# A change to a kernel

A Trainium2 kernel in raw Bass. Each change is traced through the code before it is run; then its result is given, and at the end why.

## The inputs

From the reference program:

~~~python
D_MODEL = 1024
BATCH = 1
SEQ = 256
DEPTH = 4
N_MIXERS = 3
CHUNK = 64
LN_EPS = 1e-5
RMS_EPS = 1e-6
L2_EPS = 1e-6
DN_ALPHA = (2 * DEPTH) ** 0.25
DN_BETA = (8 * DEPTH) ** -0.25
D_FF = ((8 * D_MODEL + 3 * 256 - 1) // (3 * 256)) * 256
GDN_DK = 128
GDN_DV = 128
GDN_HEADS = D_MODEL // GDN_DK
GDN_KEY = GDN_HEADS * GDN_DK
GDN_VAL = GDN_HEADS * GDN_DV
GDN_CONV = 4
GDN_QKV = 2 * GDN_KEY + GDN_VAL
GDN_IN = GDN_QKV + GDN_VAL + 2 * GDN_HEADS
HGRN_DK = 128
HGRN_HEADS = D_MODEL // HGRN_DK
HGRN_DV = D_MODEL // HGRN_HEADS
HGRN_IN = 4 * D_MODEL
GLA_HEADS = 4
GLA_KEY = D_MODEL // 2
GLA_DK = GLA_KEY // GLA_HEADS
GLA_VAL = D_MODEL
GLA_DV = GLA_VAL // GLA_HEADS
GLA_RANK = 16
GLA_TAU = 16.0
GLA_IN = 2 * GLA_KEY + 2 * GLA_VAL + GLA_RANK
N_GDN = (DEPTH + 2) // 3
N_HGRN = (DEPTH + 1) // 3
N_GLA = DEPTH // 3
F32 = jnp.float32
DEPTH_2 = 2
GROUP_WIDTH = D_MODEL // 4
HEAD_DIM = 64
N_HEADS_GROUP = GROUP_WIDTH // HEAD_DIM
D_MIX = 4 * GROUP_WIDTH
MOBA_TOPK = 3
def setup_inputs(seed=0):
    out = dict(first_inputs(seed))
    for name, value in second_inputs(seed + 1).items():
        if name != "x":
            out[name + "_2"] = value
    return out
def setup_inputs(seed=0):
    import zlib
    import numpy as np
    out = dict(_drawn_inputs(seed))
    spreads = {}
    factors = {'gdn_norm_w': 7.412,
     'hgrn_lb_logits': 8.0,
     'hgrn_norm_w': 8.0,
     'gla_b_gk': 6.282,
     'gla_norm_w': 8.0,
     'ssm_conv_b_2': 4.29,
     'ffn_conv_b_2': 3.595}
    for name, (base, spread) in spreads.items():
        noise = np.random.default_rng([zlib.crc32(name.encode()), seed]).standard_normal(out[name].shape)
        drawn = base * np.exp(spread * noise) if base else spread * noise
        out[name] = __import__('jax').numpy.asarray(drawn.astype(out[name].dtype))
    for name, factor in factors.items():
        out[name] = (out[name] * factor).astype(out[name].dtype)
    return out
~~~

## The kernel

This version passes the check below. Parts that the changes do not touch are left out, as marked.

~~~python
from contextlib import ExitStack
import numpy as np
import concourse.bass as bass
from concourse import mybir
F32 = mybir.dt.float32
F32R = mybir.dt.float32r
I32 = mybir.dt.int32
U32 = mybir.dt.uint32
ACT = mybir.ActivationFunctionType
ALU = mybir.AluOpType
AX = mybir.AxisListType
P = 128
T = 256
D = 1024
KT = D // P
DEPTH = 4
# ... lines 17 to 20 left out
RING = 6
HI = 3
EXTRA = HI
SLOT = 2048
HALF = 128
ALL = slice(0, T)
# ... lines 27 to 32 left out
CHUNK = 4 * P
# ... lines 34 to 56 left out
    def tick(self, *key):
        self._value()
        self.n += 1
        loop = self.book.loop
        if key:
            self.book.marks[(self.name,) + key] = (self.n, loop and loop.name)
        return self.sem, 1
    def name_also(self, *key):
        self.book.marks[(self.name,) + key] = (self.n, None)
    def at(self, *key, ago=0):
        n, name = self.book.marks[(self.name,) + key] if self.book.written else \
            self.book.marks.get((self.name,) + key, (1, None))
        if name is not None:
            stride = self.book.strides.get((name, self.name), 0)
            loop = self.book.loop
            if loop is not None and loop.name == name:
                return self.sem, (n - ago * stride) + loop.i * stride
            n += stride * (self.book.strides.get((name, "count"), 1) - 1)
        return self.sem, n
# ... lines 76 to 108 left out
    def release(self, signal, *key):
        self.book.marks[("free",) + self.where[key]] = signal.sem, signal.n
# ... lines 111 to 117 stand in the diff
        u = [(2048, 256, how, "v", 0) for how in ("tok0", "tok1")]
        u += [(2048 + 512, 256, how, "v", 1) for how in ("tok0", "tok1")]
        u += [(1024 + 256 * i, 256, "cm", "f", 2 * i) for i in range(4)]
        u += [(256 * i, 256, "cm", "qsilu", 2 * i) for i in range(4)]
        u += [(3072 + 256 * i, 256, "cm", "gate", 2 * i) for i in range(4)]
    elif kind == "gla":
# ... lines 124 to 126 left out
        u += [(256 * i, 256, "cm", "qscaled", 2 * i) for i in range(2)]
        u += [(512 + 256 * i, 256, "cm", "k", 2 * i) for i in range(2)]
        u += [(2048 + 256 * i, 256, "cm", "gate", 2 * i) for i in range(4)]
# ... lines 130 to 140 stand in the diff
PT_TILES = 9
R_MIXG, R_MIXB, R_FFNG, R_FFNB = 0, 32, 64, 96
R_RMSMIX, R_RMSFFN, R_LB, R_GDN, R_HGRN, R_GLA, R_BGK = 0, 16, 32, 64, 66, 67, 69
R_CONVB, R_SSMG, R_KVG, R_QG0, R_QG1, R_MOBAG, R_MLAG, R_HEADG, R_SSMD = 73, 81, 85, 87, 89, 91, 95, 99, 111
FFN_BIAS = (PT_FFN + 3) * P
def build(nc, A, out, book, layers=len(CHAIN)):
    book.restart()
    with ExitStack() as ctx:
# ... lines 149 to 159 left out
        ring = sb("ring", [P, RING, SLOT])
# ... lines 161 to 163 left out
        pj = sb("pj", [P, 32, T])
# ... lines 165 to 171 left out
        rows = sb("rows", [16, 6, T])
# ... lines 173 to 176 left out
        head = sb("head", [8, 8])
        lbs = sb("lbs", [P, 8, KT])
        hssm = sb("hssm", [4, 4])
# ... lines 180 to 201 left out
        at = mats[:, 8:16, :]
# ... lines 203 to 205 left out
        w_extra = over("w_extra", [P, SLOT], "pj", 16 * T)
        w_lo = over("w_lo", [P, RING, SLOT], "ring")
# ... lines 208 to 219 left out
        ct_t, yb_t = (a[:, :, :].rearrange("p (h c) n -> p h (c n)", c=2) for a in (ct, yb))
# ... lines 221 to 226 left out
        mlaw = flat(inv)[:, 2048:3328]
# ... lines 228 to 243 left out
        def ssm_decay(h):
            return dec[:, h, :] if h < 2 else flat(inv)[:, 3328 + TRI * (h - 2):3328 + TRI * (h - 1)]
# ... lines 246 to 273 left out
        w_loaded = [sem(f"w_loaded{i}") for i in range(RING)]
# ... lines 275 to 277 left out
        mla_loaded = sem("mla_loaded")
# ... lines 279 to 281 left out
        pool_setup, dve_setup, act_setup, pe_setup = map(signal, ("pool_setup", "dve_setup", "act_setup", "pe_setup"))
        pe_unit = signal("pe_unit")
        act_hi, dve_hi, dve_lo, pool_lo = map(signal, ("act_hi", "dve_hi", "dve_lo", "pool_lo"))
        act_proj, dve_conv = map(signal, ("act_proj", "dve_conv"))
        pe_gdn, act_gdn, dve_gdn, pool_gdn = map(signal, ("pe_gdn", "act_gdn", "dve_gdn", "pool_gdn"))
        pe_gla, act_gla, dve_gla, pool_gla = map(signal, ("pe_gla", "act_gla", "dve_gla", "pool_gla"))
        pe_four, act_four, dve_four, pool_four = map(signal, ("pe_four", "act_four", "dve_four", "pool_four"))
# ... lines 289 to 292 left out
        sizes, hi_by, low_share = [], [], []
        def unit_plan(size, engine, share):
            sizes.append(size)
            hi_by.append(engine)
            low_share.append(share)
        order, hi_slot, turn = [], [], 0
        for layer, (kind, _) in enumerate(CHAIN[:layers]):
            n_in, first = len(units_in(kind)), len(sizes)
            for n, (_, w, *_) in enumerate(units_in(kind)):
                unit_plan(KT * w, "act" if n < HI or kind == "four" else "dve", 2 if n >= (HI if layer else RING - 1) and kind == "gdn" else 8)
                hi_slot.append((n - 1 - turn) % HI if n else EXTRA)
            turn = kind != "four"
            for n in range(4):
                unit_plan(SLOT, "act" if turn and n == 0 else "dve", 8)
                hi_slot.append(EXTRA if turn and n == 0 else (n - turn) % HI)
# ... lines 308 to 314 left out
        for n, slot in enumerate(hi_slot):
# ... lines 316 to 320 left out
                    rank[what][n] = len(rank[what]) + 1
        def of_unit(sig, u, i=None):
            return sig.sem, u + 1 if i is None else i * RING + (u + 1)
        def high_part(u):
            return w_extra[:, 0:SLOT] if hi_slot[u] == EXTRA else w_hi[:, hi_slot[u], 0:SLOT]
        def hi_done(u, i=None):
            n = rank[hi_by[u]][u]
            return (act_hi if hi_by[u] == "act" else dve_hi).sem, n if i is None else i * RING + n
        def lo_done(u, i=None):
            return [(sig.sem, rank[what][u] if i is None else i * RING + rank[what][u])
                    for sig, what in ((dve_lo, "low"), (pool_lo, "pool")) if u in rank[what]]
# ... lines 332 to 336 left out
        def param_rows(tile, row, src, width=P, col=0):
            n = src.shape[0]
            PARAM_LOADS.append((stage[row:row + n, tile * P + col:tile * P + col + width], src))
        def tiles_of(ap):
            return ap.rearrange("a (t c) -> (a t) c", c=P)
        for l in range(2):
# ... lines 343 to 350 stand in the diff
            param_rows(PT_MISC, R_MOBAG, A["moba_qk_g_2"].rearrange("l a c -> (l a) c"), 64, 64 * half)
            d = A["ssm_d_2"].rearrange("l (a b) -> (l a) b", b=2)[:, half:half + 1].rearrange("r (b c) -> r b c", b=1)
            PARAM_LOADS.append((stage[R_SSMD:R_SSMD + 4, PT_MISC * P + 64 * half:PT_MISC * P + 64 * half + 64]
# ... lines 354 to 364 left out
        for dst, col, name in ((head, 0, "gdn_a_log"), (head, 2, "gdn_dt_bias"), (hssm, 0, "ssm_a_log_2"), (hssm, 2, "ssm_dt_bias_2")):
# ... lines 366 to 370 left out
        def _(pe):
            unit = fillers = 0
            def products(u, outs, tiles, width, moving, first=True, last=True, i=None, high_ready=None, low_ready=None):
# ... lines 374 to 377 left out
                pe.wait_ge(*hi_done(u, i))
# ... lines 379 to 396 left out
            def token_products(u, bank, t, k0, tiles, moving, c=0, width=CHUNK, first=True, last=True, i=None,
# ... lines 398 to 401 left out
                rows_of = slice(t * HALF, (t + 1) * HALF)
# ... lines 403 to 425 left out
            def half_after_norm(u, bank, t, norm, rows_banks=(None, None), left_came=False, before_last=None):
                if not left_came:
                    rows_to_channels(norm, t, 0, rows_banks[0])
                left = token_products(u, bank, t, 0, 4, (xh, xl), first=True, last=False,
# ... lines 430 to 440 left out
            def pair_after_norm(u, banks_, norm, keys, third):
# ... lines 442 to 445 left out
                for m, key in zip(half_after_norm(u, banks_[1], 1, norm, left_came=True), keys):
                    m.then_inc(*pe_unit.tick(*key))
            def token_pair(u, banks_, keys):
                for kh in range(2):
# ... lines 450 to 452 left out
                    m.then_inc(*pe_unit.tick(*keys[kh]))
            def rows_to_channels(n, t, c, bank=None):
                b = psum.claim(pe, "xT", n, t, c, bank=bank)
                pe.wait_ge(*((x_loaded, 16) if n < 0 else dve_norm.at("normed", n, t, c)))
                src = normed_rows(n)
# ... lines 458 to 468 left out
            def project(layer, kind, norm):
                nonlocal unit
                psum.next = 4
                for n, (c0, w, how, name, idx) in enumerate(units_in(kind)):
                    if how == "tok0":
# ... lines 474 to 481 left out
                        continue
                    if how == "tok1":
                        continue
                    ready = {}
                    if n == 0:
                        for t in range(2):
                            for c in range(2):
                                rows_to_channels(norm, t, c)
                        ready = all_rows(norm)
# ... lines 491 to 501 stand in the diff
                        params_to_columns()
                    if kind == "four":
# ... lines 504 to 519 left out
            def out_project(layer):
# ... lines 521 to 530 left out
                for c in range(2):
# ... lines 532 to 534 left out
                    m.then_inc(*pe_unit.tick("out", layer, c, 0))
                    unit += 1
                plain = CHAIN[layer][0] != "four"
                for t in range(2):
                    for c in range(2):
                        rows = (lambda: rows_to_channels(2 * layer, 0, 0, 4)) if plain and t and c else None
                        m = token_products(unit + c, psum.bank("out", layer, t, c), t, 4, 4, (xh, xl), first=False, before_last=rows,
                                           **ready(1, t, c))
                        m.then_inc(*(pe_unit.tick("out", layer, c, 1) if t else pe_norm.tick("out", layer, t, c)))
# ... lines 544 to 556 left out
            def last_downs(layer, ready, between=None):
                nonlocal unit
                early = layer >= DEPTH
                def rows_of(n, t, c):
# ... lines 561 to 607 left out
                    def run():
                        for t in range(2):
                            pe.wait_ge(*dve_ffn.at("hidden", layer, key, t))
                            for j in range(2):
                                m = nc.tensor.transpose(banks[6][:, j * T + t * HALF:j * T + (t + 1) * HALF],
                                                        hidt[:, t, j * P:(j + 1) * P], ident[:, :])
                        m.then_inc(*pe_ffn.tick("hidden T", layer, key))
# ... lines 615 to 833 left out
            def gla(layer, kind):
# ... lines 835 to 868 left out
                for g in range(4):
# ... lines 870 to 872 left out
                    for j in (2 * g, 2 * g + 1):
                        h, v0, v1 = j if kind == "hgrn" else j // 2, vb[:, 0, j * P:(j + 1) * P], vb[:, 1, j * P:(j + 1) * P]
                        c0, c1 = ((2 * (j % 2) + t) * HALF for t in range(2))
# ... lines 876 to 882 left out
            def four_ahead(layer, n):
                if n == 4:
                    b = psum.claim(pe, "c2", layer)
                    pe.wait_ge(*act_four.at("csq", layer))
# ... lines 887 to 894 left out
                    norm_sums(layer, 1)
                elif n == 7:
# ... lines 897 to 911 stand in the diff
                    b = psum.claim(pe, "mlaq", layer, g)
                    for j in range(2):
# ... lines 914 to 930 left out
            def rotated(layer, r):
                b = psum.claim(pe, "rot", layer, r)
                pe.wait_ge(*dve_four.at("roped in", layer, r))
                if r < 2:
                    nc.tensor.matmul(b[:, :], rot64[:, :], two(sq, r), start=True, stop=True)\
                        .then_inc(*pe_four.tick("rot", layer, r))
                else:
                    nc.tensor.matmul(b[0:96, :], rot96[0:96, 0:96], nsq(r)[0:96, :], start=True, stop=True)\
                        .then_inc(*pe_four.tick("rot", layer, r))
            def ssm_rows(layer):
                b = psum.claim(pe, "tok", layer)
                pe.wait_ge(*dve_four.at("rows", layer))
# ... lines 943 to 947 left out
                pe.wait_ge(*act_proj.at("xbc", layer, 1))
# ... lines 949 to 958 left out
            def four(layer):
# ... lines 960 to 1016 left out
                for m in (0, 1, 3, 2):
                    b = psum.claim(pe, "o2", layer, m)
                    pe.wait_ge(*act_four.at("o2", layer, m))
# ... lines 1020 to 1026 left out
            def norm_sums(layer, r):
                b = psum.claim(pe, "n2", layer, r)
                pe.wait_ge(*act_four.at("n2", layer, r))
# ... lines 1030 to 1034 left out
            pe.wait_ge(*pool_setup.at("identity"))
# ... lines 1036 to 1047 left out
        def _(sp):
            unit = 0
            def load(dst, src, i=None):
                nonlocal unit
                if unit >= RING:
                    sp.wait_ge(*of_unit(pe_unit, unit - RING, i))
                half = dst.shape[1] // 2
                for part in (slice(0, half), slice(half, 2 * half)):
                    sp.dma_start(dst[:, part], src[:, part]).then_inc(w_loaded[unit % RING], 16)
                unit += 1
# ... lines 1058 to 1063 stand in the diff
            def half_values(w, l, kh):
                src = w[l, kh * CHUNK:(kh + 1) * CHUNK, 420:2660].rearrange("(k p) (a n) -> p a k n", p=P, a=2)[:, :, :, 92:348]
                return ring[:, unit % RING, :].rearrange("p (k a n) -> p a k n", k=4, a=2), src
            def norm_rows(n):
# ... lines 1068 to 1070 left out
                for j, name in enumerate(names):
                    sp.dma_start(gain(n) if j == 0 else gb[:, 1, :], A[name][l:l + 1, :].to_broadcast([P, D])).then_inc(gb_loaded, 16)
            def small_loads():
                for dst, src in IN_LOADS:
                    sp.dma_start(dst, src, allow_slow_non_contiguous=True).then_inc(in_loaded, 16)
                sp.wait_ge(*pool_setup.at("stage"))
                for dst, src in PARAM_LOADS:
                    sp.dma_start(dst, src, allow_slow_non_contiguous=True).then_inc(param_loaded, 16)
            sp.dma_start(xt[:, :, :], A["x"][0].rearrange("(t p) n -> p t n", p=P)).then_inc(x_loaded, 16)
            for layer, (kind, l) in enumerate(CHAIN[:layers]):
                w_in, w_out = {"gdn": ("gdn_w_in", "gdn_w_out"), "hgrn": ("hgrn_w_in", "hgrn_w_out"),
                               "gla": ("gla_w_in", "gla_w_out"), "four": ("w_in_2", "w_out_2")}[kind]
                if kind == "gla":
                    sp.wait_ge(*pe_gdn.at("o", 0, 3))
                    sp.dma_start(wgk2, A["gla_w_gk2"][l, :, :]).then_inc(gk_loaded, 16)
                for n, (c0, width, how, name, _) in enumerate(units_in(kind)):
# ... lines 1087 to 1098 stand in the diff
                        small_loads()
                for n in range(4):
                    load(*half_columns(A[w_out], l, n % 2 * CHUNK, n // 2))
                f_in, f_out, fl = (A["ffn_w_in"], A["ffn_w_down"], layer) if layer < DEPTH else \
                    (A["ffn_w_in_2"], A["ffn_w_out_2"], l)
                F = F_TILES * P
                w_up = f_in[fl, :, :].rearrange("(k p) n -> p k n", p=P)
                w_down = f_out[fl, :, :].rearrange("(k p) n -> p k n", p=P)
                def ffn_load(what, s, i=None):
                    slot = ring[:, unit % RING, :]
# ... lines 1109 to 1111 left out
                    elif layer < DEPTH:
                        kh = what == "up"
                        src = f_in[fl, kh * CHUNK:(kh + 1) * CHUNK, :].rearrange("(k p) (g n) -> p g k n", p=P, g=2)
                        load(slot.rearrange("p (k g n) -> p g k n", k=4, g=2), src[:, :, :, bass.ds(step * 256, 256)], i)
                    else:
                        src = w_up[:, :, bass.ds(step * 256 + (F if what == "up" else 0), 256)]
# ... lines 1118 to 1124 left out
                sp.wait_ge(*mixer[0].at("o", layer, mixer[1]))
# ... lines 1126 to 1128 left out
                if layer < len(CHAIN) - 1:
                    sp.wait_ge(*dve_norm.at("normed", ffn_norm, 1, 1))
# ... lines 1131 to 1139 left out
            for t in range(2):
                for c in range(2):
                    cols_of = slice(c * CHUNK, (c + 1) * CHUNK)
                    sp.wait_ge(*dve_norm.at("residual", 2 * layers, t, c))
                    sp.dma_start(out[0, t * HALF:(t + 1) * HALF, cols_of], xt[:, t, cols_of]).then_inc(out_stored, 16)
            sp.wait_ge(out_stored, 16 * 4)
        @block.gpsimd
        def _(pool):
            g = nc.gpsimd
            def settled():
                pool.wait_ge(*pool_setup.now())
            def fill(ap, value):
                g.memset(ap, value).then_inc(*pool_setup.tick())
            def keep(ap, pattern, base, row, op=ALU.is_ge, fill_=0.0):
                settled()
                g.affine_select(out=ap, in_=ap, compare_op=op, fill=fill_, base=base, pattern=pattern,
                                channel_multiplier=row).then_inc(*pool_setup.tick())
            fill(ident[:, :], 0.0)
# ... lines 1158 to 1163 stand in the diff
                         (C_HALFPI, float(np.pi / 2)), (C_ONE, 1.0)):
                fill(const[:, c:c + 1], v)
# ... lines 1166 to 1190 left out
            g.memset(const[:, 7:8], 0.0).then_inc(*pool_setup.tick("constants"))
            unit = 0
            def split(count):
                nonlocal unit
                for _ in range(count):
                    if low_share[unit] < 8:
                        part = slice(sizes[unit] * low_share[unit] // 8, sizes[unit])
                        pool.wait_ge(*hi_done(unit))
                        g.tensor_tensor(w_lo[:, unit % RING, part], ring[:, unit % RING, part], high_part(unit)[:, part], ALU.subtract).then_inc(*pool_lo.tick())
# ... lines 1200 to 1207 left out
            for layer, (kind, _) in enumerate(CHAIN[:layers]):
# ... lines 1209 to 1214 left out
                pool.wait_ge(*act_gdn.at("decay", layer, 0))
# ... lines 1216 to 1225 left out
        def _(act):
            def run(sig, out_, in_, func, *key, **kw):
                nc.scalar.activation(out_, in_, func, **kw).then_inc(*sig.tick(*key))
# ... lines 1229 to 1237 left out
            def log1p_exp(sig, ap, in_, *key):
                run(sig, ap, in_, ACT.Abs)
                act.wait_ge(*sig.now())
                run(sig, ap, ap, ACT.Exp, scale=-1.0)
                act.wait_ge(*sig.now())
                run(sig, ap, ap, ACT.Ln, *key, bias=1.0)
# ... lines 1244 to 1249 left out
            def rows_high(n, t, c):
                act.wait_ge(*pe_norm.at("xT", n, t, c))
                run(act_norm, xh[:, 4 * c:4 * c + 4, t * HALF:(t + 1) * HALF],
                    psum.bank("xT", n, t, c)[:, :].rearrange("p (k n) -> p k n", k=4), ACT.Copy, "x hi", n, t, c)
            unit = 0
            def cast(count=1, i=None):
                nonlocal unit
                for u in order[unit:unit + count]:
                    if hi_by[u] == "act":
                        n = sizes[u]
                        act.wait_ge(*loaded(u, i))
                        if slot_before[u] is not None:
                            act.wait_ge(*of_unit(pe_unit, slot_before[u], i))
                        nc.scalar.activation(high_part(u)[:, 0:n], ring[:, u % RING, 0:n], ACT.Copy).then_inc(*act_hi.tick())
                unit += count
            def project(layer, kind, l):
                for n, (c0, w, how, name, idx) in enumerate(units_in(kind)):
                    s = act_proj
                    if n + HI < len(units_in(kind)):
# ... lines 1269 to 1271 left out
                    if how == "tok1":
                        act.wait_ge(*pe_unit.at("unit", layer, n))
# ... lines 1274 to 1287 left out
                    if name == "conv":
                        act.wait_ge(*dve_conv.at("conv", layer, idx // 2))
                        run(s, pj2(idx), pj2(idx), ACT.Silu, "conv", layer, idx // 2)
                        if n == N_QK:
# ... lines 1292 to 1308 stand in the diff
                        run(s, pj2(24 + idx), b[:, :], ACT.Silu, "gate", layer, idx)
                    elif name == "f":
                        run(s, pj2(8 + idx), b[:, :], ACT.Copy, "f", layer, idx)
# ... lines 1312 to 1316 left out
                    elif name == "gk":
                        run(s, rows[0:16, 4, :], b[0:16, 0:T], ACT.Copy, "gk", layer)
                    elif name == "qscaled":
# ... lines 1320 to 1336 stand in the diff
                    if kind == "gdn" and n == N_CONV + 3:
                        qk_rstds(layer, (6, 7))
                    if kind == "four":
# ... lines 1340 to 1347 left out
                act.wait_ge(*act_proj.now())
                if kind in ("hgrn", "gla"):
                    log_exp_tables()
            def four_ahead(layer, l, n):
                s = act_four
                def n_rstd(r):
                    act.wait_ge(*pe_four.at("n2", layer, r))
                    if r >= 3:
                        act.wait_ge(*(dve_four.at("cn", layer) if r == 3 else dve_four.at("roped in", layer, r - 4)))
                    rows_of = slice(0, P if r < 2 else 96)
                    rstd(s, stat[rows_of, r % 4, :], psum.bank("n2", layer, r)[rows_of, :], ("n2", layer, r), 1.0 / (64 if r < 2 else 96),
                         C_RMS_EPS, "rstd", layer, "n", r)
                if n == 3:
                    act.wait_ge(*act_proj.now())
# ... lines 1362 to 1369 left out
                elif n == 5:
                    act.wait_ge(*act_proj.now())
                    for r in range(2):
                        run(s, nsq(r), pj2(2 * r), ACT.Square, "n2", layer, r)
                    mla_copies(layer)
# ... lines 1375 to 1380 stand in the diff
                elif n == 8:
                    run(act_proj, pj2(16), pj2(16), ACT.Silu, "z", layer)
                    for c in range(4):
                        act.wait_ge(*dve_conv.at("conv", layer, c // 2))
                        run(act_proj, pj[:, 18 + c, :], pj[:, 18 + c, :], ACT.Silu, "xbc", layer, c // 2,
# ... lines 1386 to 1395 stand in the diff
                    act.wait_ge(*pe_four.at("mlaq", layer, g))
                    run(s, yb_t[0:96, 2 * g:2 * g + 2, :].rearrange("p a n -> p (a n)"),
                        psum.bank("mlaq", layer, g)[0:96, :], ACT.Copy, "mlaq", layer, g)
# ... lines 1399 to 1555 left out
            def gdn(layer, l):
# ... lines 1557 to 1581 left out
                def product(lv, g):
                    act.wait_ge(*pe_gdn.at("cx", layer, lv, g))
                    rows_of = slice(0 if lv < 6 else HALF2, HALF)
# ... lines 1585 to 1609 left out
            def gla_decays(layer, kind):
# ... lines 1611 to 1616 left out
                else:
                    for g in range(2):
                        act.wait_ge(*pe_gla.at("gk", layer, g))
                        b = psum.bank("gk", layer, g)
                        for j in range(2):
                            c = 2 * g + j
                            run(s, pj[:, 8 + c, :], b[:, j * T:(j + 1) * T], ACT.Identity, "gk", layer, g,
                                bias=par(PT_MISC * P + R_BGK + c))
# ... lines 1625 to 1668 left out
            def four(layer, l):
# ... lines 1670 to 1673 left out
                for n in range(8 + 4):
                    if n < 8:
# ... lines 1676 to 1683 left out
                        if n % 2 == 0:
                            h = n // 2
                            act.wait_ge(*dve_four.at("z", layer, h))
# ... lines 1687 to 1697 left out
                order = (0, 1, 3, 2)
                for m in order:
# ... lines 1700 to 1702 left out
                    else:
                        act.wait_ge(*dve_four.at("gated", layer))
                        run(s, two(sq, 3), oc4[:, 3, :], ACT.Square, "o2", layer, 3)
                def high(m):
                    act.wait_ge(*dve_four.at("mixed", layer, m))
                    run(s, two(xh, m), two(y, m), ACT.Copy, "mixed hi", layer, m)
                for n, m in enumerate(order):
# ... lines 1710 to 1713 left out
                    if n == 1:
                        high(order[0])
                        high(order[1])
                high(order[2])
                high(order[3])
# ... lines 1719 to 1724 stand in the diff
                mix, after = 2 * layer, 2 * layer + 1
                if kind == "four":
                    if layer == DEPTH:
# ... lines 1728 to 1744 left out
        def _(dve):
# ... lines 1746 to 1748 left out
            def ts(sig, out_, a, s1, op0, s2=None, op1=None, *key):
                if op1 is None:
                    v.tensor_scalar(out_, a, s1, None, op0).then_inc(*sig.tick(*key))
                else:
                    v.tensor_scalar(out_, a, s1, s2, op0, op1).then_inc(*sig.tick(*key))
# ... lines 1754 to 1759 left out
            def conv(sig, dsts, srcs, weights, taps, key, biases=None, interleaved=None):
# ... lines 1761 to 1765 left out
                for back in range(1, taps):
                    dve.wait_ge(*sig.now())
                    for n, (d, s) in enumerate(zip(dsts, srcs)):
                        k = key if back == taps - 1 else ()
                        stt(sig, d[:, back:T], s[:, 0:T - back], weights(n, taps - 1 - back), d[:, back:T],
                            ALU.mult, ALU.add, *k)
            unit = 0
            def split(count=1, i=None):
                nonlocal unit
                for u in order[unit:unit + count]:
                    n, share = sizes[u], sizes[u] * low_share[u] // 8
                    w, high = ring[:, u % RING, :], high_part(u)
                    if hi_by[u] == "dve":
                        dve.wait_ge(*loaded(u, i))
                        if slot_before[u] is not None:
                            dve.wait_ge(*of_unit(pe_unit, slot_before[u], i))
                        v.tensor_copy(high[:, 0:n], w[:, 0:n]).then_inc(*dve_hi.tick())
                    dve.wait_ge(*hi_done(u, i))
                    v.tensor_tensor(w_lo[:, u % RING, 0:share], w[:, 0:share], high[:, 0:share], ALU.subtract).then_inc(*dve_lo.tick())
                unit += count
            def hidden_parts(par_, *key):
                high, low, src = flat(hid_hi[:, par_]), flat(hid_lo[:, par_]), flat(hid[:, par_])
                dve.wait_ge(*dve_ffn.now())
                v.tensor_copy(high, src).then_inc(*dve_ffn.tick())
                dve.wait_ge(*dve_ffn.now())
                tt(dve_ffn, low, src, high, ALU.subtract, "hidden lo", *key)
            def setup():
                s = dve_setup
                dve.wait_ge(*pool_setup.at("constants"))
# ... lines 1795 to 1802 left out
            def angles(j):
                s = dve_setup
                turn = sq[:, 0:4, :]
# ... lines 1806 to 1827 left out
            def project(layer, kind, l):
                for n, (c0, w, how, name, idx) in enumerate(units_in(kind)):
# ... lines 1830 to 1853 left out
                    dve.wait_ge(*pe_unit.at("unit", layer, n))
# ... lines 1855 to 1860 left out
            def four_ahead(layer, l, n):
# ... lines 1862 to 1866 left out
                def roped_in(r):
                    n, q, o = pair(r)
                    dve.wait_ge(*act_four.at("rstd", layer, "n", r))
                    g = PT_MISC * P + (R_MOBAG + 2 * l + r if r < 2 else R_MLAG + 2 * l + (r - 2) // 2)
                    stt(s, o, q, params[0:n, g:g + 1], stat[0:n, r % 4, :], ALU.mult, ALU.mult, "roped in", layer, r)
                def rope(r):
                    n, q, o = pair(r)
                    c = 1 if r < 2 else 3
                    sin = trig[0:n, c:c + 1, :].to_broadcast([n, 2, T])
                    dve.wait_ge(*pe_four.at("rot", layer, r))
                    half = oc4[0:n, r % 4, :].rearrange("p (a n) -> p a n", a=2)
                    dve.wait_ge(*s.now())
                    tt(s, half, psum.bank("rot", layer, r)[0:n, :].rearrange("p (a n) -> p a n", a=2), sin, ALU.mult)
                    psum.release(s, "rot", layer, r)
                    dve.wait_ge(*s.now())
# ... lines 1882 to 1887 stand in the diff
                        stat[0:64, 3, 0:T], ALU.mult, ALU.mult)
                    dve.wait_ge(*act_four.at("c rstd", layer, 1))
                    stt(s, pj[:, 8, :], pj[:, 8, :], par(PT_MISC * P + R_KVG + l), stat[:, 3, T:2 * T], ALU.mult, ALU.mult,
                        "cn", layer)
                elif n == 6:
                    roped_in(0)
                    roped_in(1)
# ... lines 1895 to 1906 stand in the diff
                    dve.wait_ge(*s.now())
# ... lines 1908 to 1916 stand in the diff
                dve.wait_ge(*pe_four.at("tok", layer))
                v.tensor_copy(cols[:, 0:4, 0:4], psum.bank("tok", layer)[:, 0:32].rearrange("p (a h) -> p a h", a=4)[:, :, 0:4])\
# ... lines 1919 to 1937 left out
            def residual(n, key, scale, t, c):
                if key[0] == "out":
                    dve.wait_ge(*(pe_norm.at("out", key[1], t, c) if t == 0 else pe_unit.at("out", key[1], c, 1)))
                    where = "out", key[1], t, c
                else:
                    dve.wait_ge(*(pe_norm.at("down", key[1], t, c) if (t, c) != (1, 1) else pe_unit.at("down", key[1], "last")))
# ... lines 1944 to 2313 left out
            def four(layer, l):
# ... lines 2315 to 2370 left out
                order = (0, 1, 3, 2)
# ... lines 2372 to 2421 left out
def write(nc, arrays, book, layers=len(CHAIN)):
    A = {n: nc.dram_tensor(f"in_{n}_dram", a.shape, mybir.dt.from_np(a.dtype), kind="ExternalInput").ap()
# ... lines 2424 to 2437 left out
~~~

## The check

Each version is built for the chip and then run in the instruction-level simulator with its race detector on. The run must end, and the outputs must be finite and agree with the reference within bounds. A version can fail by a data race, a semaphore race, a deadlock, NaN or inf, wrong values, a read of memory that it has not written, or a refusal by the build. The simulator fills memory that was never written with NaN and refuses most reads of bytes that still belong to an earlier tile.

## Change 1, to the kernel above

~~~diff
--- before.py
+++ after.py
@@ -111,7 +111,7 @@
 N_QK, N_CONV = 8, 12
 def units_in(kind):
     if kind == "gdn":
-        u = [(4096, 16, "pair8", "ba", 0)]
+        u = [(4096, 40, "pair8", "ba", 0)]
         u += [(256 * i, 256, "cm", "conv", 2 * i) for i in range(12)]
         u += [(3072 + 256 * i, 256, "cm", "gate", 2 * i) for i in range(4)]
     elif kind == "hgrn":
@@ -130,11 +130,10 @@
     else:
         mla, sb, ssm = 768, 1120, 1888
         u = [(512, 256, how, "vv", 0) for how in ("tok0", "tok1")]
-        u += [(mla, 192, "cq", "cq", 0), (mla + 192, 160, "ckv", "ckv", 0)]
+        u += [(mla, 256, "cm", "cq", 0), (mla + 256, 100, "rest", "ckv", 0)]
         u += [(0, 256, "cm", "plain", 0), (256, 256, "cm", "plain", 2)]
         u += [(ssm, 256, "cm", "z", 0)]
         u += [(ssm + 256 + 256 * i, 256, "cm", "xbc", 2 * i) for i in range(2)]
-        u += [(ssm + 768, 4, "row4", "dt", 0)]
         u += [(sb, 256, "cm", "plain", 10), (sb + 256, 256, "cm", "plain", 12)]
     return u
 PT_LN, PT_CONV, PT_MISC, PT_SSM, PT_FFN = 0, 1, 3, 4, 5
@@ -343,8 +342,10 @@
             param_rows(PT_CONV + l, 0, tiles_of(A["gdn_conv_w"][l]))
         for row, name in ((R_LB, "hgrn_lb_logits"),
                           (R_GDN, "gdn_norm_w"), (R_HGRN, "hgrn_norm_w"), (R_GLA, "gla_norm_w"), (R_BGK, "gla_b_gk"),
-                          (R_CONVB, "ssm_conv_b_2"), (R_SSMG, "ssm_norm_g_2"), (R_KVG, "mla_kv_norm_g_2")):
+                          (R_CONVB, "ssm_conv_b_2"), (R_SSMG, "ssm_norm_g_2")):
             param_rows(PT_MISC, row, tiles_of(A[name]))
+        for half in range(2):
+            param_rows(PT_MISC, R_KVG, A["mla_kv_norm_g_2"][:, 64 * (1 - half):64 * (2 - half)], 64, 64 * half)
         param_rows(PT_MISC, R_QG0, A["mla_q_norm_g_2"][:, 0:P])
         param_rows(PT_MISC, R_QG1, A["mla_q_norm_g_2"][:, P:P + 64], 64)
         for half in range(2):
@@ -491,11 +492,10 @@
                     b = psum.claim(pe, "proj", layer, n)
                     left, right = b[:, 0:T], b[:, T:2 * T]
                     outs = {"cm": [(left, 0, P, ALL), (right, P, P, ALL)],
-                            "pair8": [(b[0:8, 0:T], 0, 8, ALL), (b[0:8, T:2 * T], 8, 8, ALL)],
+                            "pair8": [(b[0:40, 0:T], 0, 40, ALL)],
                             "row16": [(b[0:16, 0:T], 0, 16, ALL)],
-                            "row4": [(b[0:4, 0:T], 0, 4, ALL)],
-                            "cq": [(left, 0, P, ALL), (b[0:64, T:2 * T], P, 64, ALL)],
-                            "ckv": [(left, 0, P, ALL), (b[0:96, T:2 * T], 64, 96, ALL)]}[how]
+                            "rest": [(b[0:100, 0:T], 0, 100, ALL)],
+                            }[how]
                     products(unit, outs, KT, w, (xh, xl), **ready).then_inc(*pe_unit.tick("unit", layer, n))
                     unit += 1
                     if layer == 0 and n == 2:
@@ -897,15 +897,12 @@
                     for r in range(2, 6):
                         norm_sums(layer, r)
                 elif n == 8:
-                    rotated(layer, 0)
-                    rotated(layer, 1)
+                    for r in range(6):
+                        rotated(layer, r)
                 elif n == 9:
-                    for r in range(2, 6):
-                        rotated(layer, r)
-                elif n == 10:
                     ssm_rows(layer)
             def mla_products(layer):
-                pe.wait_ge(mla_loaded, 48 * (layer - DEPTH + 1))
+                pe.wait_ge(mla_loaded, 64 * (layer - DEPTH + 1))
                 pe.wait_ge(*dve_four.at("cn", layer))
                 cq0, cq1, ckv = pj[:, 6, :], pj[0:64, 7, :], pj[:, 8, :]
                 for g in range(2):
@@ -1058,6 +1055,19 @@
             def columns(w, l, c0, width):
                 src = w[l, :, c0:c0 + width].rearrange("(k p) n -> p k n", p=P)
                 return ring[:, unit % RING, 0:KT * width].rearrange("p (k n) -> p k n", k=KT), src
+            def load_rest(w, l, c0):
+                nonlocal unit
+                sp.wait_ge(*of_unit(pe_unit, unit - RING))
+                dst = ring[:, unit % RING, 0:KT * 100].rearrange("p (k n) -> p k n", k=KT)
+                rows_of = w[l, :, :].rearrange("(k p) n -> p k n", p=P)
+                sp.dma_start(dst[:, :, 0:96], rows_of[:, :, c0:c0 + 96]).then_inc(w_loaded[unit % RING], 16)
+                sp.dma_start(dst[:, :, 96:100], rows_of[:, :, 2656:2660]).then_inc(w_loaded[unit % RING], 16)
+                unit += 1
+            def two_by_eight(w, l, c0):
+                src = w[l, :, c0:c0 + 16].rearrange("(k p) (a n) -> p a k n", p=P, a=2)
+                rows_of = ring[:, unit % RING, 0:KT * 40].rearrange("p (k n) -> p k n", k=KT)
+                spread_out = rows_of.rearrange("p k (a n) -> p a k n", a=5)[:, 0:5:4, :, :]
+                return spread_out, src
             def half_columns(w, l, c0, kh):
                 src = w[l, kh * CHUNK:(kh + 1) * CHUNK, c0:c0 + CHUNK].rearrange("(k p) n -> p k n", p=P)
                 return ring[:, unit % RING, :].rearrange("p (k n) -> p k n", k=4), src
@@ -1087,12 +1097,17 @@
                     if kind == "four" and n == 4:
                         sp.wait_ge(*(dve_gdn.at("mixed", layer - 1, 3) if layer == DEPTH else pe_four.at("o", layer - 1, 2)))
                         for dst, src in ((mlaw[:, 0:384], A["mla_w_uq_2"][l, 0:P, :]), (mlaw[0:64, 384:768], A["mla_w_uq_2"][l, P:P + 64, :]),
-                                         (mlaw[:, 768:1280], A["mla_w_ukv_2"][l, :, :])):
+                                         (mlaw[64:128, 768:1280], A["mla_w_ukv_2"][l, 0:64, :]),
+                                         (mlaw[0:64, 768:1280], A["mla_w_ukv_2"][l, 64:128, :])):
                             sp.dma_start(dst, src).then_inc(mla_loaded, 16)
                     if name == "vv":
                         load(*half_values(A[w_in], l, how == "tok1"))
                     elif how in ("tok0", "tok1"):
                         load(*half_columns(A[w_in], l, c0, how == "tok1"))
+                    elif how == "rest":
+                        load_rest(A[w_in], l, c0)
+                    elif how == "pair8":
+                        load(*two_by_eight(A[w_in], l, c0))
                     else:
                         load(*columns(A[w_in], l, c0, width))
                     if layer == 0 and n == HI:
@@ -1158,6 +1173,8 @@
             settled()
             g.affine_select(out=ident[:, :], in_=ident[:, :], compare_op=ALU.not_equal, fill=1.0, base=0,
                             pattern=[[-1, P]], channel_multiplier=1).then_inc(*pool_setup.tick("identity"))
+            gaps = ring[:, 0, 0:KT * 40].rearrange("p (k n) -> p k n", k=KT)[:, :, 8:32]
+            g.memset(gaps, 0.0).then_inc(*pool_setup.tick("gaps"))
             g.memset(stage[:, 0:PT_TILES * P], 0.0).then_inc(*pool_setup.tick("stage"))
             fill(ones[:, :], 1.0)
             for c, v in ((C_LN_EPS, 1e-5), (C_RMS_EPS, 1e-6), (C_QSCALE, -0.5 * float(np.log(128.0))),
@@ -1292,17 +1309,14 @@
                             act.wait_ge(*s.now())
                             qk_squares(layer)
                         continue
-                    if kind == "four" and n == 11:
-                        for h in range(4):
-                            act.wait_ge(*dve_four.at("difference", layer, h))
-                            run(act_four, ssm_decay(h), ssm_decay(h), ACT.Exp, "decay", layer, h)
                     if kind == "gdn" and n == N_CONV + 3:
                         act.wait_ge(*s.now())
                         log_exp_tables()
                         qk_rstds(layer, range(6))
                     act.wait_ge(*pe_unit.at("unit", layer, n))
                     if name == "ba":
-                        run(s, rows[0:8, 2:4, :].rearrange("p a n -> p (a n)"), b[0:8, :], ACT.Copy, "ba", layer)
+                        run(s, rows[0:8, 2, :], b[0:8, 0:T], ACT.Copy)
+                        run(s, rows[0:8, 3, :], b[32:40, 0:T], ACT.Copy, "ba", layer)
                     elif name == "gate" and kind == "gdn" and idx >= 4:
                         run(s, pj2(24 + idx), b[:, :], ACT.Copy, "gate in", layer, idx)
                     elif name == "gate":
@@ -1320,17 +1334,17 @@
                         run(s, pj2(idx), b[:, :], ACT.Copy, "q", layer, idx, scale=128.0 ** -0.5)
                     elif name == "k":
                         run(s, pj2(4 + idx), b[:, :], ACT.Copy, "k", layer, idx)
-                    elif name == "dt":
-                        run(s, rows[0:4, 2, :], b[0:4, 0:T], ACT.Copy, "dt", layer)
                     elif name == "plain":
                         run(s, pj2(idx), b[:, :], ACT.Copy, "plain", layer, idx)
                     elif name == "cq":
                         run(s, pj[:, 6, :], b[:, 0:T], ACT.Copy)
-                        run(s, pj[0:64, 7, :], b[0:64, T:2 * T], ACT.Copy, "cq", layer)
+                        run(s, pj[0:64, 7, :], b[0:64, T:2 * T], ACT.Copy)
+                        run(s, pj[64:P, 8, :], b[64:P, T:2 * T], ACT.Copy, "cq", layer)
                     elif name == "ckv":
-                        run(s, pj[:, 8, :], b[:, 0:T], ACT.Copy)
-                        run(s, yb_t[64:96, 4:8, :], b[64:96, T:2 * T].rearrange("p (a n) -> p a n", a=1).to_broadcast([32, 4, T]),
+                        run(s, pj[0:64, 8, :], b[0:64, 0:T], ACT.Copy)
+                        run(s, yb_t[64:96, 4:8, :], b[64:96, 0:T].rearrange("p (a n) -> p a n", a=1).to_broadcast([32, 4, T]),
                             ACT.Copy, "ckv", layer)
+                        run(s, rows[0:4, 2, :], b[96:100, 0:T], ACT.Copy, "dt", layer)
                     elif name == "z":
                         run(s, pj2(16), b[:, :], ACT.Copy, "z in", layer)
                     psum.release(s, *key)
@@ -1375,6 +1389,9 @@
                 elif n == 6:
                     n_rstd(0)
                     n_rstd(1)
+                    act.wait_ge(*dve_four.at("dt + bias", layer))
+                    log1p_exp(s, rows[0:4, 3, :], rows[0:4, 2, :], "log1p dt", layer)
+                    run(s, head[0:4, 6:7], hssm[0:4, l:l + 1], ACT.Exp, "a", layer)
                 elif n == 7:
                     for r in range(2, 6):
                         n_rstd(r)
@@ -1386,10 +1403,10 @@
                             bias=par(PT_MISC * P + R_CONVB + l * 4 + c))
                     act.wait_ge(*act_proj.now())
                     log_exp_tables()
-                elif n == 9:
-                    act.wait_ge(*dve_four.at("dt + bias", layer))
-                    log1p_exp(s, rows[0:4, 3, :], rows[0:4, 2, :], "log1p dt", layer)
-                    run(s, head[0:4, 6:7], hssm[0:4, l:l + 1], ACT.Exp, "a", layer)
+                elif n == 10:
+                    for h in range(4):
+                        act.wait_ge(*dve_four.at("difference", layer, h))
+                        run(s, ssm_decay(h), ssm_decay(h), ACT.Exp, "decay", layer, h)
             def mla_copies(layer):
                 s = act_four
                 for g in range(2):
@@ -1719,6 +1736,7 @@
             for t in range(2):
                 for c in range(2):
                     rows_high(-1, t, c)
+            act.wait_ge(*pool_setup.at("gaps"))
             cast(HI)
             act.wait_ge(*pool_setup.at("constants"))
             for layer, (kind, l) in enumerate(CHAIN[:layers]):
@@ -1882,6 +1900,8 @@
                     dve.wait_ge(*pool_four.at("cos", layer, r))
                     tt(s, q, o, oc4[0:n, r % 4, :], ALU.add, "roped", layer, r)
                 if n == 4:
+                    dve.wait_ge(*act_proj.at("dt", layer))
+                    ts(s, rows[0:4, 2, :], rows[0:4, 2, :], hssm[0:4, 2 + l:3 + l], ALU.add, None, None, "dt + bias", layer)
                     dve.wait_ge(*act_four.at("c rstd", layer, 0))
                     stt(s, pj[:, 6, :], pj[:, 6, :], par(PT_MISC * P + R_QG0 + l), stat[:, 3, 0:T], ALU.mult, ALU.mult)
                     stt(s, pj[0:64, 7, :], pj[0:64, 7, :], params[0:64, PT_MISC * P + R_QG1 + l:PT_MISC * P + R_QG1 + l + 1],
@@ -1895,12 +1915,6 @@
                 elif n == 7:
                     for r in range(2, 6):
                         roped_in(r)
-                elif n == 8:
-                    rope(0)
-                    rope(1)
-                elif n == 9:
-                    dve.wait_ge(*act_proj.at("dt", layer))
-                    ts(s, rows[0:4, 2, :], rows[0:4, 2, :], hssm[0:4, 2 + l:3 + l], ALU.add, None, None, "dt + bias", layer)
                     dve.wait_ge(*act_four.at("log1p dt", layer))
                     stt(s, rows[0:4, 1, :], rows[0:4, 2, :], 0.0, rows[0:4, 3, :], ALU.max, ALU.add)
                     dve.wait_ge(*act_four.at("a", layer))
@@ -1908,9 +1922,10 @@
                     ts(s, rows[0:4, 2, :], rows[0:4, 1, :], head[0:4, 6:7], ALU.mult, -1.0, ALU.mult)
                     dve.wait_ge(*s.now())
                     scan(s, rows[0:4, 0, :], rows[0:4, 2, :], "rows", layer)
-                    for r in range(2, 6):
+                elif n == 8:
+                    for r in range(6):
                         rope(r)
-                elif n == 10:
+                elif n == 9:
                     ssm_differences(layer)
             def ssm_differences(layer):
                 s = dve_four
~~~

### Trace

1. The diff in order.
 - `units_in`: "ba" goes from width 16 to 40. In "four", cq becomes 256 "cm", ckv becomes 100 "rest", and the dt unit goes, so 12 units become 11.
 - Params: the two R_KVG rows are filled in swapped 64-column halves.
 - PE `outs`: new shapes for "pair8" and "rest".
 - PE `four_ahead`: all six `rotated` at n=8, `ssm_rows` at n=9; `mla_loaded` threshold 64 per layer.
 - SP: `load_rest`, `two_by_eight`, and the `mlaw` ukv load split in two.
 - Pool: memset of ring slot 0 gaps, tick "gaps"; ACT waits on it.
 - ACT: copies for "ba", "cq", "ckv" and dt; log1p dt at n=6; decay Exp at n=10.
 - DVE: dt + bias at n=4, rows and scan at n=7, six ropes at n=8, differences at n=9.

2. Are the ba columns placed correctly? `two_by_eight` views 40 columns as a=5 groups of 8 and takes `0:5:4`, groups 0 and 4: columns 0–7 and 32–39. The destination is [P, 2, 8, 8], and the source has the same shape. `load` halves dim 1: 2 // 2 = 1, parts 0:1 and 1:2, two DMAs of 16 each, total 32, as other units give. One product writes `b[0:40, 0:T]`; ACT reads `b[0:8, 0:T]` and `b[32:40, 0:T]` into `rows` 2 and 3. Starts 0 and 32 are quadrant starts. The "ba" mark sits on the second copy, whose count covers the first.

3. Who writes columns 8–31 before the cast reads `ring[:, u % RING, 0:320]`? At layer 0, unit 0, slot 0, pool does: `gaps` is the same 320 columns sliced `8:32`. The DMA writes the other bytes, so neither overlaps the other. ACT runs `act.wait_ge(*pool_setup.at("gaps"))` before `cast(HI)`, besides the load wait. DVE subtracts after `hi_done`, which follows the cast. Unit 0 of layer 0 has `low_share` 8 (n=0 is below RING-1=5), so pool has no share there. Closed for the first layer.

4. The later gdn layer uses another ring position and no memset. Are its gaps unwritten or racing? By then the slot held earlier units, and `w_lo` overlays `ring`, so the gap bytes are finite old residuals. Their writers precede the previous unit's products, then `pe_unit`, then SP's `wait_ge(*of_unit(pe_unit, unit - RING, i))`, then the load, then ACT's load wait. The garbage gives output rows 8–31 only, since each stationary column makes its own output row. No copy reads them.

5. Does the MLA permutation agree everywhere? The cq unit covers columns 768–1023: 192 of cq, then ckv 0–63. Its right half is output rows for columns 128–255: partitions 0–63 are cq 128–191 and go to `pj[0:64, 7]`; partitions 64–127 are ckv 0–63 and go to `pj[64:P, 8]`. The rest unit starts at 1024: ckv 64–127 to `pj[0:64, 8]`, the 32 rope columns at `b[64:96]`, and dt at `b[96:100]` from 2656 = 1888 + 768. Weights match: `mlaw[64:128, 768:1280]` gets rows 0:64, and `mlaw[0:64, ...]` gets 64:128. Gain: half 0 takes `[:, 64:128]` to columns 0–63, half 1 takes `[:, 0:64]` to 64–127. The squared sum is over all partitions. DMAs per layer are now four, 4 × 16 = 64, equal to the new threshold.

6. Is `pj[64:P, 8]`, now written one unit earlier, a hazard? ACT writes it after `pe_unit` of unit 2. The TensorE page says matmuls complete in program order, so the previous layer's `ckv` products are finished. The first "four" layer follows a gdn layer and an FFN; units 0 and 1 already depend on that layer's norm output.

7. `load_rest`: the wait is `unit - RING`, two DMAs of 96 and 4 columns fill all 100, and the semaphore gains 32 like other units. `sizes` is 8 × 100 = 800, so casts read only loaded bytes. Does the missing `i` matter? Input units stand outside the FFN loops, where other calls also pass none.

8. Unit count and high slots. With 11 units, the first four layer (turn true) ends with n=10 on (10-1-1)%3 = 2, then out unit 0 on 0. The second (turn false) ends on 9%3 = 0 and out unit 0 also takes 0. Could the consecutive slot collide? `slot_before` guards both cast and split with a `pe_unit` wait; the old first layer had (11-2)%3 = 0 followed by 0, the same adjacency. Its table lines are left out, but it is computed from `hi_slot`.

9. dt chain, for a cycle. ACT copies dt at unit 3; DVE adds bias in n=4 after `act_proj.at("dt")`; ACT n=6 waits "dt + bias"; DVE n=7 waits "log1p dt" and "a", then scans; PE n=9 waits "rows" and xbc, whose Silu is in ACT n=8; DVE n=9 waits "tok"; ACT n=10 waits "difference". Every wait points to an earlier or same-numbered stage. DVE's multiply ahead of the scan rewrites `rows[0:4, 2]` only after "log1p dt", which follows ACT's read.

10. Six rotations at n=8. PE waits "roped in" r, done in DVE n=6 and n=7. If a claim wraps onto an earlier rot bank, it waits for `psum.release` in `rope(r)`, which DVE reaches after that bank's own rotation tick. `rope(0)` through `rope(5)` keep their order, so reuse of `oc4[r % 4]` by 4 and 5 comes after 0 and 1. Bank claim lines are left out.

11. New operand legality: ACT reads PSUM at starts 32, 64 and 96 with 8, 32 or 64, and 4 partitions; outputs are SBUF at 0 or 64. Pool memsets SBUF only. Matmul outputs begin at partition 0 and span T=256 fp32, within one 2 KiB bank.

12. The calls of `four_ahead` for ACT at n=10 are on left-out lines; the loop does reach n=10, the last of 11 units. Nothing printed fails. The riskiest new access is the cast of unfilled gap columns, closed by the "gaps" wait at layer 0 and by earlier slot contents later. The forecast is a pass, with residual doubt over unprinted interleaving.

Verdict before the run: it passes the check (chance of passing: 75 in 100).

### Result

The version read memory that it had not written, or went out of bounds.

~~~text
RuntimeError: Attempt to read data for sbuf tensor ring (id: 6) accessed memory that's potentially conflicting with
  - w_lo_52 (line 154, 
~~~

## Trying a fix

The message refuses a read through `ring` of bytes that belong to `w_lo_52`; 154 is a line of its cut list. The ring's other casts and splits read only bytes loaded for their unit. The "ba" cast is 8 * 40 = 320 wide, while `two_by_eight` loads columns 0-7 and 32-39. Layer 0 has the `gaps` memset. The next gdn layer has none: a past unit's split likely wrote its residual there through `w_lo`, and the cast of `ring[:, u % RING, 0:n]` then reads it. The 16-to-40 widening set this off; step 4 took finite bytes for readable ones. Each "ba" load must write all 40 columns through `ring`. Doing so in its two DMAs keeps the slot wait and the count of 32. The memset must then go, since it would race with the load. `load_rest` already fills its 100 columns.

~~~diff
--- before.py
+++ after.py
@@ -1064,9 +1064,13 @@
                 sp.dma_start(dst[:, :, 96:100], rows_of[:, :, 2656:2660]).then_inc(w_loaded[unit % RING], 16)
                 unit += 1
-            def two_by_eight(w, l, c0):
-                src = w[l, :, c0:c0 + 16].rearrange("(k p) (a n) -> p a k n", p=P, a=2)
-                rows_of = ring[:, unit % RING, 0:KT * 40].rearrange("p (k n) -> p k n", k=KT)
-                spread_out = rows_of.rearrange("p k (a n) -> p a k n", a=5)[:, 0:5:4, :, :]
-                return spread_out, src
+            def load_two_by_eight(w, l, c0):
+                nonlocal unit
+                if unit >= RING:
+                    sp.wait_ge(*of_unit(pe_unit, unit - RING))
+                dst = ring[:, unit % RING, 0:KT * 40].rearrange("p (k n) -> p k n", k=KT)
+                rows_of = w[l, :, :].rearrange("(k p) n -> p k n", p=P)
+                sp.dma_start(dst[:, :, 0:8], rows_of[:, :, c0:c0 + 8]).then_inc(w_loaded[unit % RING], 16)
+                sp.dma_start(dst[:, :, 8:40], rows_of[:, :, c0 - 16:c0 + 16]).then_inc(w_loaded[unit % RING], 16)
+                unit += 1
             def half_columns(w, l, c0, kh):
                 src = w[l, kh * CHUNK:(kh + 1) * CHUNK, c0:c0 + CHUNK].rearrange("(k p) n -> p k n", p=P)
@@ -1108,5 +1112,5 @@
                         load_rest(A[w_in], l, c0)
                     elif how == "pair8":
-                        load(*two_by_eight(A[w_in], l, c0))
+                        load_two_by_eight(A[w_in], l, c0)
                     else:
                         load(*columns(A[w_in], l, c0, width))
@@ -1174,6 +1178,4 @@
             g.affine_select(out=ident[:, :], in_=ident[:, :], compare_op=ALU.not_equal, fill=1.0, base=0,
                             pattern=[[-1, P]], channel_multiplier=1).then_inc(*pool_setup.tick("identity"))
-            gaps = ring[:, 0, 0:KT * 40].rearrange("p (k n) -> p k n", k=KT)[:, :, 8:32]
-            g.memset(gaps, 0.0).then_inc(*pool_setup.tick("gaps"))
             g.memset(stage[:, 0:PT_TILES * P], 0.0).then_inc(*pool_setup.tick("stage"))
             fill(ones[:, :], 1.0)
@@ -1737,5 +1739,4 @@
                 for c in range(2):
                     rows_high(-1, t, c)
-            act.wait_ge(*pool_setup.at("gaps"))
             cast(HI)
             act.wait_ge(*pool_setup.at("constants"))
~~~

The second DMA puts source columns 4080-4111 at 8-39, so 4104-4111 land at 32-39 and the gaps hold finite weights written through `ring`; 4112 is exactly the input width. Output rows 8-31 are never copied. Both DMAs add 32 in total, and the `pe_unit` wait still guards slot reuse. No waiter on "gaps" remains. The main doubt is a fault in the reordered "four" layers, which the stopped run had not reached. Chance of passing: 77 in 100.

The patched version passed the check.

The run confirms that once the two "ba" DMAs write all 40 columns, the refused read is gone and the reordered "four" layers pass; the patched version was not run on a chip. The patch cures the fault for the check. It drops the `gaps` memset and its wait, and loads 24 more columns for each "ba" unit. "must write all 40 columns" is too strong: it would also do for the cast, the split and the products all to read only the loaded groups.

## Why change 1 failed

The deciding rule is the check's own: most reads of bytes that still belong to another tile are refused, this cast's read among them, whatever finite value they hold and however well the accesses are ordered. `w_lo = over("w_lo", [P, RING, SLOT], "ring")` gives the same bytes a second name. Before the change the "ba" unit was 16 columns wide and its load covered all 8 × 16 = 128 elements of the cast, so each byte had been taken back for the first name before it was read.

A chip should not be harmed (not run): the leftovers are ordered by `pe_unit` and finite, and by `lhsT.T @ rhs` in the Trainium skill's TensorE page they reach output rows 8–31 only, which no copy reads.

On a chip. Only the checker objects to this; by the code and the pages no harm to the result on a chip follows (not run).

The trace in hindsight. Step 4 went wrong. It found the very bytes and their last writer, "the gap bytes are finite old residuals", then closed the question on ordering and finiteness. It assumed that a finite, ordered value may be read under any name. The check's text and the split's output `w_lo[:, u % RING, 0:share]` were both printed. Setting the 128 loaded elements against the 320 cast, under the name `ring`, would have shown the refusal before the run.

Step 12 repeats the error with "by earlier slot contents later". Step 3 holds for layer 0 only, as it says. Step 7 asked the right question, whether loads fill every byte the cast reads, but asked it only of `load_rest`, where 96 + 4 = 100 columns do. The patched version makes the same true of the "ba" unit, with 8 + 32 = 40.

To carry over. When a padded unit is loaded only in part into a slot with an overlaid second name, check for every later reuse that each byte read was last written under the name it is read by; ordering and finite leftovers do not satisfy this checker.
